# A change to a kernel

A Trainium2 kernel in raw Bass. Each change is traced through the code before it is run; then its result is given, and at the end why.

## The inputs

From the reference program:

~~~python
D_MODEL = 1024
BATCH = 1
SEQ = 256
DEPTH = 2
MEM_LEN = 256
HEAD_DIM = 64
N_SELF_HEADS = 12
N_KV_HEADS_SWA = 3
N_CROSS_HEADS = 4
SWA_WINDOW = 128
BLOCK = 128
ROPE_THETA = 10000.0
D_FF = 3584
N_EXPERTS = 8
TOP_K = 2
RMS_EPS = 1e-6
N_MIXERS = 2
MAX_START = 4096
SELF_W = N_SELF_HEADS * HEAD_DIM
KV_W_SWA = N_KV_HEADS_SWA * HEAD_DIM
CROSS_W = N_CROSS_HEADS * HEAD_DIM
IN_W_SWA = SELF_W + 2 * KV_W_SWA + CROSS_W
IN_W_SB = 3 * SELF_W + CROSS_W
MIX_W = SELF_W + CROSS_W
kernel_name = "hybrid_swa_stickbreak_memx_moe"
_drawn_inputs = setup_inputs
def setup_inputs(seed: int = 0) -> dict:
    key = jax.random.key(seed)
    ks = jax.random.split(key, 32)
    f32 = jnp.float32
    def nrm(k, shape, fan_in):
        return jax.random.normal(k, shape, f32) * (fan_in ** -0.5)
    def gain(k):
        return 1.0 + 0.05 * jax.random.normal(k, (D_MODEL,), f32)
    x = jax.random.normal(ks[0], (BATCH, SEQ, D_MODEL), f32)
    mem = jax.random.normal(ks[1], (BATCH, MEM_LEN, D_MODEL), f32)
    start = jax.random.randint(ks[2], (BATCH, 1), 0, MAX_START, dtype=jnp.int32)
    positions = start + jnp.arange(SEQ, dtype=jnp.int32)[None, :]
    return {
        "x": x,
        "mem": mem,
        "positions": positions,
        "l0_attn_pre_g": gain(ks[3]),
        "l0_mem_g": gain(ks[4]),
        "l0_w_in": nrm(ks[5], (D_MODEL, IN_W_SWA), D_MODEL),
        "l0_w_mem_kv": nrm(ks[6], (D_MODEL, 2 * CROSS_W), D_MODEL),
        "l0_sinks": 0.5 * jax.random.normal(ks[7], (N_SELF_HEADS,), f32),
        "l0_w_out": nrm(ks[8], (MIX_W, D_MODEL), MIX_W),
        "l0_attn_post_g": gain(ks[9]),
        "l0_ffn_pre_g": gain(ks[10]),
        "l0_w_gate": nrm(ks[11], (D_MODEL, D_FF), D_MODEL),
        "l0_w_up": nrm(ks[12], (D_MODEL, D_FF), D_MODEL),
        "l0_w_down": nrm(ks[13], (D_FF, D_MODEL), D_FF),
        "l0_ffn_post_g": gain(ks[14]),
        "l1_attn_pre_g": gain(ks[15]),
        "l1_mem_g": gain(ks[16]),
        "l1_w_in": nrm(ks[17], (D_MODEL, IN_W_SB), D_MODEL),
        "l1_w_mem_kv": nrm(ks[18], (D_MODEL, 2 * CROSS_W), D_MODEL),
        "l1_w_out": nrm(ks[19], (MIX_W, D_MODEL), MIX_W),
        "l1_attn_post_g": gain(ks[20]),
        "l1_ffn_pre_g": gain(ks[21]),
        "l1_w_router": nrm(ks[22], (D_MODEL, N_EXPERTS), D_MODEL),
        "l1_w_gate": nrm(ks[23], (N_EXPERTS, D_MODEL, D_FF), D_MODEL),
        "l1_w_up": nrm(ks[24], (N_EXPERTS, D_MODEL, D_FF), D_MODEL),
        "l1_w_down": nrm(ks[25], (N_EXPERTS, D_FF, D_MODEL), D_FF),
        "l1_ffn_post_g": gain(ks[26]),
    }
def setup_inputs(seed=0):
    import zlib
    import numpy as np
    out = dict(_drawn_inputs(seed))
    spreads = {}
    factors = {'l1_mem_g': 8.0}
    for name, (base, spread) in spreads.items():
        noise = np.random.default_rng([zlib.crc32(name.encode()), seed]).standard_normal(out[name].shape)
        drawn = base * np.exp(spread * noise) if base else spread * noise
        out[name] = __import__('jax').numpy.asarray(drawn.astype(out[name].dtype))
    for name, factor in factors.items():
        out[name] = (out[name] * factor).astype(out[name].dtype)
    return out
~~~

## The kernel

This version passes the check below. Parts that the changes do not touch are left out, as marked.

~~~python
from contextlib import ExitStack
import concourse.bass as bass
from concourse import mybir
P = 128
D = 1024
KD = D // P
S = 256
NT = S // P
HD = 64
NH = 12
NKV = 3
NC = 4
# ... lines 13 to 79 left out
        self.at = {}
# ... lines 81 to 83 left out
        self.at[label] = (bank, n + 1)
        return self.drained[bank], n
    def full(self, label):
        bank, n = self.at[label]
        return self.filled[bank], n
    def empty(self, label):
        bank, n = self.at[label]
# ... lines 91 to 95 left out
def trunk(nc, t):
    with ExitStack() as ctx:
# ... lines 98 to 134 left out
        before = work[:, P:2 * P]
# ... lines 136 to 158 left out
        sums = sb("sums", [P, NE])
# ... lines 160 to 190 left out
        psum = ctx.enter_context(nc.psum_tensor("psum", [P, 8, 512], F32))
# ... lines 192 to 252 left out
        def bank(b, lo=0, hi=512):
# ... lines 254 to 383 left out
        def cut1_cols(i):
            h = PW // 2
            return {CUT1 - 2: slice(0, h), CUT1 - 1: slice(h, PW)}.get(i, slice(0, PW))
        def cut1_parts(i):
            return [x[:, CUT1_SLOT[i], cut1_cols(i)] for x in (w_hi, w_lo)]
        def mix1(k, cs):
            if k < 4:
                return x_hi[:, k, cs], x_lo[:, k, cs]
            r = slice((k - 4) % 2 * S + (cs.start or 0), (k - 4) % 2 * S + (cs.stop or S))
            return h_hi[:, (k - 4) // 2, r], h_lo[:, (k - 4) // 2, r]
        def cut1_at(i, c):
            return [x.rearrange("p (c n) -> p c n", c=c) for x in cut1_parts(i)]
        block = ctx.enter_context(nc.Block())
        @block.tensor
        def _(pe):
            n_raw = [0]
            class Block:
                def __init__(self, w=FB, halves=range(2)):
                    self.n, self.w = n_raw[0], w
                    for half in halves:
                        self.landed(half)
                    n_raw[0] += 2
                def landed(self, half):
                    n = self.n + half
                    pe.wait_ge(raw_full[n % RAW], 16 * (n // RAW + 1))
                def at(self, k, lo, hi):
                    return raw_at(self.n + k // 4, 4, self.w)[:, k % 4, lo:hi]
                def done(self, label):
                    free_after[self.n] = free_after[self.n + 1] = bk.full(label)
            def begin(label, b):
                s, n = bk.fill(label, b)
                if n > 0:
                    pe.wait_ge(s, n)
            def end(ins, label):
                ins.then_inc(bk.full_sem(label), 1)
            def turn(norm, tag, banks, tiles=range(NT), src=xn):
                for tt in tiles:
                    pe.wait_ge(scaled, SCALED_COUNT[norm, tt])
                    for hf in range(2):
                        label = (tag, tt, hf)
                        begin(label, banks[2 * tt + hf])
                        for c in range(4):
                            k = 4 * hf + c
                            ins = pe.transpose(bank(banks[2 * tt + hf], c * P, (c + 1) * P),
                                               src[:, tt, k * P:(k + 1) * P], ident[:, :])
                        end(ins, label)
            def turned(tag, tt=None):
                for u in range(NT):
                    if tt in (None, u):
                        for hf in range(2):
                            pe.wait_ge(*bk.empty((tag, u, hf)))
            n_used = [0]
            def turn_memory(tt):
                pe.wait_ge(mem_in[tt], 16)
                for hf in range(2):
                    label = ("mem0T", tt, hf)
                    begin(label, 2 * tt + hf)
                    for c in range(4):
                        k = 4 * hf + c
                        ins = pe.transpose(bank(2 * tt + hf, c * P, (c + 1) * P), memb[:, tt, k * P:(k + 1) * P],
                                           ident[:, :])
                    end(ins, label)
            def memory_rows(w, tt, ks):
                label = ("kv0", tt)
                for k in ks:
                    if k == 0:
                        begin(label, 6 + tt)
                        pe.wait_ge(kv_first_in, 16)
                    if k % 4 == 0:
                        pe.wait_ge(*bk.empty(("mem0T", tt, k // 4)))
                    if k in (2, 4):
                        w.landed(k // 4)
                    ins = pe.matmul(bank(6 + tt), memT[:, k, tt * P:(tt + 1) * P], w.at(k, 0, 512),
                                    start=(k == 0), stop=(k == KD - 1))
                    if k == 3:
                        ins.then_inc(used, 1)
                        n_used[0] += 1
                        free_after[w.n] = (used, n_used[0])
                    if k == KD - 1:
                        end(ins, label)
                        free_after[w.n + 1] = bk.full(label)
            def turn_memory_keys(b):
                begin(("kmT", 0), b)
                for tt in range(NT):
                    pe.wait_ge(*bk.empty(("kv0", tt)))
                    for c in range(2):
                        ins = pe.transpose(bank(b, c * S + tt * P, c * S + (tt + 1) * P),
                                           km_rows[:, tt, c * P:(c + 1) * P], ident[:, :])
                end(ins, ("kmT", 0))
            def thrice(out, x, w, first, last):
                pe.matmul(out, x[0], w[0], start=first, stop=False, skip_group_check=True)
                pe.matmul(out, x[0], w[1], start=False, stop=False, skip_group_check=True)
                return pe.matmul(out, x[1], w[0], start=False, stop=last, skip_group_check=True)
            def wait_cut0(i):
                pe.wait_ge(lo_ok, i + 1)
            def in_block(tag, banks, i, half):
                wait_cut0(i + half)
                w = [y.rearrange("p (c n) -> p c n", c=4) for y in cut0_parts(i + half)]
                for tt in range(NT):
                    label = ("in", tag, tt)
                    if half == 0:
                        begin(label, banks[tt])
                    for c in range(4):
                        k = 4 * half + c
                        ins = thrice(bank(banks[tt], 0, 384), [y[:, k, tt * P:(tt + 1) * P] for y in (x_hi, x_lo)],
                                     [y[:, c, :] for y in w], k == 0, k == KD - 1)
                    if half == 1:
                        end(ins, label)
                if half == 0:
                    ins.then_inc(used, 1)
                    n_used[0] += 1
                    cut0_free[i] = (used, n_used[0])
                else:
                    cut0_free[i + 1] = bk.full(("in", tag, NT - 1))
            def memory_queries(c):
                if c == 0:
                    begin(("qcT", 0), 7)
                for k in range(KD):
                    wait_cut0(6 + k // 4)
                    w = [y.rearrange("p (c n) -> p c n", c=4)[:, k % 4, c * P:(c + 1) * P]
                         for y in cut0_parts(6 + k // 4)]
                    ins = thrice(bank(7, c * S, (c + 1) * S), w, [y[:, k, :] for y in (x_hi, x_lo)],
                                 c == 0 and k == 0, k == KD - 1)
                if c == 1:
                    end(ins, ("qcT", 0))
                    cut0_free[6] = cut0_free[7] = bk.full(("qcT", 0))
            def turn_queries(tag, tt, b):
                pe.wait_ge(roped, ROPE.index((tag, tt)) + 1)
                label = ("qT", tag, tt)
                begin(label, b)
                for c in range(3):
                    ins = pe.transpose(bank(b, c * P, (c + 1) * P), rope_q[:, tt, c * P:(c + 1) * P], ident[:, :])
                end(ins, label)
            def turn_keys(tt, b):
                pe.wait_ge(roped, ROPE.index(("k", tt)) + 1)
                begin(("kT", tt), b)
                for g in range(NKV):
                    ins = pe.transpose(bank(b, g * P, (g + 1) * P),
                                       kdup[:, tt, g, :, :].rearrange("p u c -> p (u c)"), ident[:, :])
                end(ins, ("kT", tt))
            def scores(u, layer, i, tt, q, k, keys):
                lo, hi = keys
                masked = layer == 0 and i < NKV
                K = hi - lo
                for b in range(2):
                    begin(("s", u, b), 2 * (u % 2) + b)
                    if masked:
                        pe.matmul(bank(2 * (u % 2) + b, 0, 2 * K).rearrange("p (h k) -> p h k", h=2), ident_b[:, :],
                                  band_b[:, 2 * P - K:2 * P].unsqueeze(1).to_broadcast((P, 2, K)),
                                  start=True, stop=False, skip_group_check=True)
                for s2 in range(2):
                    for b in range(2):
                        r = slice(HD * b, HD * b + HD)
                        kc = k[r, i if layer == 0 and i < NKV else s2, lo:hi]
                        qc = q[r, (2 * i if i < NKV else 0) + s2, tt * P:(tt + 1) * P]
                        ins = pe.matmul(bank(2 * (u % 2) + b, s2 * K, (s2 + 1) * K), qc, kc,
                                        start=not masked, stop=True, skip_group_check=True)
                        if s2 == 1:
                            end(ins, ("s", u, b))
            def turn_probs(u, nk):
                pe.wait_ge(norm_ok, u + 1)
                for b in range(2):
                    begin(("pT", u, b), 4 + b)
                    for s2 in range(2):
                        for kt in range(nk):
                            ins = pe.transpose(bank(4 + b, (s2 * 2 + kt) * P, (s2 * 2 + kt + 1) * P),
                                               probs[:, u % 2, b, s2, kt * P:(kt + 1) * P], ident[:, :])
                    end(ins, ("pT", u, b))
            def weigh(u, i, nk, val, kt0, bb=None):
                bb = 6 + u % 2 if bb is None else bb
                begin(("o", u), bb)
                for b in range(2):
                    pe.wait_ge(*bk.empty(("pT", u, b)))
                for s2 in range(2):
                    for b in range(2):
                        h = (0 if i < NKV else 2 * s2 + b) * HD + (i * HD if i < NKV else 0)
                        for kt in range(nk):
                            ins = pe.matmul(psum[HD * b:HD * b + HD, bb, s2 * P:(s2 + 1) * P],
                                            val[:, kt0 + kt, h:h + HD], probsT(u)[:, b, s2, kt, :],
                                            start=(kt == 0), stop=(kt == nk - 1), skip_group_check=True)
# ... lines 564 to 582 left out
            def warm(n):
                for _ in range(n):
                    pe.matmul(bank(5, 0, P), ident[:, :], ident[:, :], start=True, stop=True, skip_group_check=True)
# ... lines 586 to 711 left out
                            n_used[0] += 1
                            cut_free[m] = (used, n_used[0])
            for b in range(NB):
                if b == 0:
                    for half in range(2):
                        pe.wait_ge(*bk.empty(("f0T", 0, half)))
                        gate_up("g", b, 0, [half])
                    gate_up("u", b, 0, [0], (0, 1))
                    turn(FPRE0, "f0T", (4, 5, 6, 7), [1])
                    gate_up("u", b, 0, [0], (2, 3))
                    for half in range(2):
                        pe.wait_ge(*bk.empty(("f0T", 1, half)))
                        gate_up("g", b, 1, [half])
                    gate_up("u", b, 1, [0])
                    gate_up("u", b, 0, [1])
                    gate_up("u", b, 1, [1])
                    continue
                gate_up("g", b, 0)
                turn_hidden(b - 1, 0)
                gate_up("g", b, 1)
                turn_hidden(b - 1, 1)
                gate_up("u", b, 0)
                gate_up("u", b, 1)
                if b >= 1:
                    down(b - 1, 0)
                    if b == NB - 1:
                        turn_hidden(b, 0)
                    down(b - 1, 1)
            turn_hidden(NB - 1, 1)
            turn(MEM1, "mem1T", (4, 5, 6, 7), src=memb)
            down(NB - 1, 0)
            down(NB - 1, 1)
            n_raw[0] = FFN0 + NPC
            turned("mem1T")
            def wait_cut1(i):
                pe.wait_ge(lo_ok, BASE1 + i + 1)
            def memory_rows1(tt, ks):
                for k in ks:
                    if k == 0:
                        begin(("kv1", tt), 4 + tt)
                    if k % 4 == 0:
                        wait_cut1(k // 4)
                    w = [y[:, k % 4, :] for y in cut1_at(k // 4, 4)]
                    ins = thrice(bank(4 + tt), [y[:, k, tt * P:(tt + 1) * P] for y in (memT_hi, memT_lo)], w,
                                 k == 0, k == KD - 1)
                if ks[-1] == KD - 1:
                    end(ins, ("kv1", tt))
                return ins
            memory_rows1(0, range(4))
            memory_rows1(1, range(4)).then_inc(used, 1)
            n_used[0] += 1
            cut1_free[0] = (used, n_used[0])
            turn(PRE1, "x1T", (0, 1, 2, 3), [0])
            for tt in range(NT):
                memory_rows1(tt, range(4, KD))
            cut1_free[1] = bk.full(("kv1", 1))
            turn(PRE1, "x1T", (0, 1, 2, 3), [1])
            turned("x1T", 0)
            def rows3(label, b, tt, i, lo, hi):
                begin(label, b)
                for k in range(KD):
                    if k % 4 == 0:
                        wait_cut1(i + k // 4)
                    w = [y[:, k % 4, lo:hi] for y in cut1_at(i + k // 4, 4)]
                    x = [y[:, k, tt * P:(tt + 1) * P] for y in (x_hi, x_lo)]
                    ins = thrice(bank(b, 0, hi - lo), x, w, k == 0, k == KD - 1)
                end(ins, label)
            def cols3(label, b, i, los, split):
                begin(label, b)
                for n, lo in enumerate(los):
                    for k in range(KD):
                        m, c = (i + k // split, k % split)
                        if c == 0:
                            wait_cut1(m)
                        w = [y[:, c, lo:lo + P] for y in cut1_at(m, split)]
                        ins = thrice(bank(b, n * S, (n + 1) * S), w, [y[:, k, :] for y in (x_hi, x_lo)],
                                     k == 0, k == KD - 1)
                end(ins, label)
            HEAD_CUT = {("q", 2): 4, ("k", 2): 5, ("q", 0): 8, ("k", 0): 9, ("q", 1): 10, ("k", 1): 11}
            def head_cols_in(kind, g, b):
                i = HEAD_CUT[kind, g]
                cols3((kind, g), b, i, (0, 128), KD)
                cut1_free[i] = bk.full((kind, g))
            def stick_scores(p):
                for b in range(2):
                    bb = 2 * (p % 2) + b
                    begin(("z", p, b), bb)
                    pe.matmul(bank(bb).rearrange("p (n c) -> p n c", c=P)[:, 0:3:2, :], ident_b[:, :],
                              band_b[:, 0:P].unsqueeze(1).to_broadcast((P, 2, P)), start=True, stop=False,
                              skip_group_check=True)
                for b in range(2):
                    bb = 2 * (p % 2) + b
                    r = slice(HD * b, HD * b + HD)
                    pe.matmul(bank(bb, 0, 256), kT[r, p, 0:P], qT[r, p, :], start=False, stop=False,
                              skip_group_check=True)
                    ins = pe.matmul(bank(bb, 256, 384), kT[r, p, P:2 * P], qT[r, p, P:2 * P], start=False,
                                    stop=False, skip_group_check=True)
                    end(ins, ("z", p, b))
            def stick_sums(*pairs):
                for ok, part in ((soft_high, soft_hi), (soft_b, soft_lo)):
                    for p in pairs:
                        for b in range(2):
                            bb = 2 * (p % 2) + b
                            if ok is soft_high:
                                pe.wait_ge(soft_high, 2 * PAIR_COUNT[p] - 1 + b)
                                begin(("zc", p, b), bb)
                            elif b == 0:
                                pe.wait_ge(soft_b, PAIR_COUNT[p])
                            pe.matmul(bank(bb, P, 2 * P), ones_neg_r, part[:, p % 2, b, 256:384], start=False,
                                      stop=False, skip_group_check=True)
                            ins = pe.matmul(bank(bb, 0, 384), upper_r, part[:, p % 2, b, :], start=False,
                                            stop=ok is soft_b, skip_group_check=True)
                            if ok is soft_b:
                                end(ins, ("zc", p, b))
            def stick_weigh(p, bb):
                for b in range(2):
                    pe.wait_ge(*bk.empty(("zc", p, b)))
                begin(("os", p), bb)
                for b in range(2):
                    h = (2 * p + b) * HD
                    o = psum[HD * b:HD * b + HD, bb, :]
                    pe.matmul(o[:, 0:256], v[:, 0, h:h + HD], stick[:, p % 2, b, 0:256], start=True,
                              stop=False, skip_group_check=True)
                    ins = pe.matmul(o[:, P:2 * P], v[:, 1, h:h + HD], stick[:, p % 2, b, 256:384],
                                    start=False, stop=True, skip_group_check=True)
                end(ins, ("os", p))
            def drained_all(*labels):
                for label in labels:
                    pe.wait_ge(*bk.empty(label))
            rows3(("v1b", 0), 6, 0, 2, 0, 256)
            turned("x1T", 1)
            cols3(("qcT", 1), 4, 2, (256, 384), 4)
            begin(("kmT", 1), 5)
            for tt in range(NT):
                for c in range(2):
                    ins = pe.transpose(bank(5, c * S + tt * P, c * S + (tt + 1) * P),
                                       km_rows1[:, tt, c * P:(c + 1) * P], ident[:, :])
            end(ins, ("kmT", 1))
            rows3(("v1b", 1), 7, 1, 2, 0, 256)
            cut1_free[2] = cut1_free[3] = bk.full(("v1b", 1))
            drained_all(("qcT", 1), ("kmT", 1))
            for u, layer, g, tt, q, k, keys, val, kt0 in UNITS1:
                scores(u, layer, g, tt, q, k, keys)
            head_cols_in("q", 2, 6)
            head_cols_in("k", 2, 7)
            for u, layer, g, tt, q, k, keys, val, kt0 in UNITS1:
                turn_probs(u, MEM // P)
            drained_all(("q", 2), ("k", 2))
            stick_scores(4)
            stick_scores(5)
            for tt in range(NT):
                rows3(("v1a", tt), 6 + tt, tt, 6, 0, 512)
            cut1_free[6] = cut1_free[7] = bk.full(("v1a", 1))
            for u, layer, g, tt, q, k, keys, val, kt0 in UNITS1:
                weigh(u, g, MEM // P, val, kt0, 4 + u % 2)
            stick_sums(4, 5)
            head_cols_in("q", 0, 6)
            head_cols_in("k", 0, 7)
            drained_all(("v1b", 0), ("v1b", 1))
            stick_weigh(4, 4)
            stick_weigh(5, 5)
            drained_all(("q", 0), ("k", 0))
            stick_scores(0)
            stick_scores(1)
            head_cols_in("q", 1, 6)
            stick_sums(0, 1)
            head_cols_in("k", 1, 7)
            drained_all(("v1a", 0), ("v1a", 1))
            stick_weigh(0, 4)
            stick_weigh(1, 5)
            drained_all(("q", 1), ("k", 1))
            stick_scores(2)
            stick_scores(3)
            def mix_part1(tt, hf, ks):
                label = ("mix", 1, tt, hf)
                if tt == 0 and ks[0] == 0:
                    begin(label, MIX1[tt] + hf)
                for k in ks:
                    if k < 6 or hf == 0:
                        i, c = 12 + 2 * (k // 4) + hf, k % 4
                    else:
                        i, c = CUT1 - 1, k % 2
                    wait_cut1(i)
                    w = cut1_at(i, 2 if i >= CUT1 - 2 else 4)
                    ins = thrice(bank(MIX1[tt] + hf), mix1(k, slice(tt * P, (tt + 1) * P)),
                                 [y[:, c, :] for y in w], k == (0, 4)[tt], k == 3)
                return ins
            drained_all(*[("o", u[0]) for u in UNITS1], ("os", 4), ("os", 5), ("os", 0), ("os", 1))
            def mix_late(tt):
                drained_all(("os", 2), ("os", 3))
                for hf in range(2):
                    end(mix_part1(tt, hf, (2, 3)), ("mix", 1, tt, hf))
                    cut1_free[12 + hf] = bk.full(("mix", 1, tt, hf))
            begin(("mix", 1, 1, 0), MIX1[1])
            for hf in range(2):
                mix_part1(0, hf, (0, 1))
            mix_part1(0, 0, (4, 5, 6, 7))
            ins = mix_part1(1, 0, (4, 5, 6, 7))
            ins.then_inc(used, 1)
            n_used[0] += 1
            cut1_free[14] = (used, n_used[0])
            stick_sums(2, 3)
            for k in (4, 6):
                mix_part1(0, 1, (k, k + 1))
            stick_weigh(2, 0)
            stick_weigh(3, 1)
            begin(("mix", 1, 1, 1), MIX1[1] + 1)
            for k in (4, 6):
                ins = mix_part1(1, 1, (k, k + 1))
            ins.then_inc(used, 1)
            n_used[0] += 1
            cut1_free[15] = (used, n_used[0])
            mix_late(0)
            for hf in range(2):
                mix_part1(1, hf, (0, 1))
            mix_late(1)
            def keep_running(n):
                pe.wait_ge(drained[1], bk.count[1])
                for _ in range(n):
                    pe.matmul(bank(1), h_hi[:, 0, 0:P], h_hi[:, 1, :],
                              start=True, stop=True, skip_group_check=True)
            def router_part(tt, b, half):
                pe.wait_ge(*bk.empty(("f1T", tt, half)))
                if half == 0:
                    begin(("parts", tt), b)
                for q in range(QUAD):
                    k = 4 * half + q
                    ins = pe.matmul(psum[G * q:G * q + G, b, 0:P], wr4[:, k, :, :].rearrange("p r e -> p (r e)"),
                                    xT[:, k, tt * P:(tt + 1) * P], start=(half == 0), stop=(half == 1),
                                    skip_group_check=True)
                if half == 1:
                    end(ins, ("parts", tt))
            def router_rows(tt, b):
                pe.wait_ge(*bk.empty(("parts", tt)))
                begin(("logits", tt), b)
                end(pe.matmul(bank(b, 0, NE), part_logits[:, tt, :], sums[:, :], start=True, stop=True),
                    ("logits", tt))
            def turn_rows(tt, hf, b):
                if (tt, hf) == (1, 0):
                    pe.wait_ge(half_added, 1)
                else:
                    pe.wait_ge(added, 5 + tt)
                label = ("f1T", tt, hf)
                begin(label, b)
                for c in range(4):
                    k = 4 * hf + c
                    ins = pe.transpose(bank(b, c * P, (c + 1) * P), hres[:, tt, k * P:(k + 1) * P], ident[:, :])
                end(ins, label)
            for hf in range(2):
                turn_rows(0, hf, 2 + hf)
            keep_running(3)
# ... lines 963 to 997 left out
            def expert_job(j, last, second_half=None):
# ... lines 999 to 1002 left out
                def expert_cols(kind, blk, second_half=None):
                    w = FB_E[blk] // QUAD
                    b0 = 0 if kind == "g" else NGRP
                    for k in range(KD):
# ... lines 1007 to 1009 left out
                        for g in range(NGRP):
                            for c in range(QUAD):
                                ins = pe.matmul(psum[G * c:G * c + G, b0 + g, 0:w], picked[:, g, k, :],
                                                x[:, w * c:w * c + w], start=(k == 0), stop=(k == KD - 1),
                                                skip_group_check=True)
                        ins.then_inc(eaten, 1)
                def expert_down(blk):
# ... lines 1017 to 1019 left out
                    for i in range(n):
                        x = landed("d", blk, i).rearrange("p (c n) -> p c n", c=2)
                        first, final = blk == 0 and i == 0, blk == 1 and i == n - 1
                        for c in range(2):
                            for q, (hf, g) in enumerate(((0, 0), (0, 1), (0, 2), (1, 0))):
                                pe.matmul(psum[G * q:G * q + G, 6, :], h[:, g, 2 * i + c, :],
                                          x[:, c, hf * 512:(hf + 1) * 512], start=(first and c == 0),
                                          stop=(final and c == 1), skip_group_check=True)
                        for q, (g, c) in enumerate(((1, 0), (2, 0), (1, 1), (2, 1))):
                            ins = pe.matmul(psum[G * q:G * q + G, 7, :], h[:, g, 2 * i + c, :], x[:, c, 512:1024],
                                            start=first, stop=final, skip_group_check=True)
# ... lines 1031 to 1049 left out
                if last:
                    turn_last()
                expert_down(1)
                if not last:
                    return
                pe.wait_ge(pickT_ok, 1)
                pe.matmul(bank(1), ident[:, :], hid_e[:, 0:512], start=True, stop=True, skip_group_check=True)
                pe.wait_ge(below_ok, NT)
                def own(n, part, tt):
                    b, hf = ((0, 0), (0, 1), (1, 1))[n]
                    return pe.matmul(bank(2 + 2 * tt + hf), pickT[:, n, tt, :], part[:, b, :],
                                     start=False, stop=False, skip_group_check=True)
# ... lines 1062 to 1083 left out
        def _(act):
# ... lines 1085 to 1295 left out
            def stick_out(p):
                raise_part(("os", p), mix1(p, slice(0, S))[0], bank(bk.at["os", p][0], 0, 256))
# ... lines 1298 to 1350 left out
            def square_half(n, tt, hf, src, ok):
                cs = slice(hf * 512, (hf + 1) * 512)
# ... lines 1353 to 1369 left out
            for hf in range(2):
                cs = slice(hf * KD // 2, (hf + 1) * KD // 2)
# ... lines 1372 to 1385 left out
            def expert_job(j, last):
# ... lines 1387 to 1395 left out
                if last:
# ... lines 1397 to 1438 left out
        def _(dve):
# ... lines 1440 to 1530 left out
            def lower_turned(tag, tt):
                for hf in range(2):
                    label = (tag, tt, hf)
                    part = (slice(None), slice(4 * hf, 4 * hf + 4), slice(tt * P, (tt + 1) * P))
# ... lines 1535 to 1547 left out
            def gain_turned(tt, hf):
                label = ("mem0T", tt, hf)
                dve.wait_ge(*bk.full(label))
                ks = slice(4 * hf, 4 * hf + 4)
# ... lines 1552 to 1636 left out
            for i, (kind, b, half) in enumerate(pieces):
# ... lines 1638 to 1641 left out
                if (kind, b, half) == ("d", NB - 1, 0):
                    for u in range(NT):
                        for hf in range(2):
                            label = ("mem1T", u, hf)
                            part = (slice(None), slice(4 * hf, 4 * hf + 4), slice(u * P, (u + 1) * P))
# ... lines 1647 to 1701 left out
            def stick_low(p):
                hi, lo = mix1(p, slice(0, S))
# ... lines 1704 to 1758 left out
            halves = [slice(hf * D // 2, (hf + 1) * D // 2) for hf in range(2)]
# ... lines 1760 to 1838 left out
            def expert_job(j, last):
# ... lines 1840 to 1854 left out
                if not last:
# ... lines 1856 to 1859 left out
                if last:
# ... lines 1861 to 1890 left out
            def end_gain(tt, hf):
# ... lines 1892 to 1895 left out
                cs = slice(hf * 512, (hf + 1) * 512)
# ... lines 1897 to 1911 left out
        def _(pool):
# ... lines 1913 to 1924 left out
            def inverse_rms(norm, tt):
                x = rstd[:, norm, tt:tt + 1]
                if (norm, tt) in BY_HALVES:
                    n, first, second = BY_HALVES[norm, tt]
                    pool.wait_ge(*first)
# ... lines 1930 to 1936 left out
            BY_HALVES = {(FPOST1, 0): (0, (end_squared, 1), (end_squared, 2)),
# ... lines 1938 to 1976 left out
            def expert_rows():
# ... lines 1978 to 2003 left out
                for tt in range(NT):
                    for c, x in enumerate((pick_last, pick_at)):
                        for b, lo, hi, first in LAST_SLOTS:
                            ins = pool.tensor_scalar(x[:, b, tt, lo:hi], iota_s[:, first:first + hi - lo],
# ... lines 2008 to 2165 left out
~~~

## The check

Each version is built for the chip and then run in the instruction-level simulator with its race detector on. The run must end, and the outputs must be finite and agree with the reference within bounds. A version can fail by a data race, a semaphore race, a deadlock, NaN or inf, wrong values, a read of memory that it has not written, or a refusal by the build. The simulator fills memory that was never written with NaN and refuses most reads of bytes that still belong to an earlier tile. The race detector takes semaphore waits and drains, with what follows from them, as order. Queue order serves between TensorE's matmuls and transposes, except in the row-tile case below; on another engine it does not order a compute instruction's write after an earlier compute instruction's read, whatever the distance. It also counts as data races, when nothing orders them, two engines on one PSUM bank and 32-partition quadrant, reads included; two matmuls from different row tiles of one tiling mode into one bank and quadrant; and two Pool instructions in which different Q7 cores both read or both write the same 16 partitions, the cores being counted from each operand's start partition. A wait on an engine's compute instruction covers its earlier compute instructions. Most reads of SBUF or PSUM bytes last written under another tensor's name are refused, padding included.

## Change 1, to the kernel above

~~~diff
--- before.py
+++ after.py
@@ -471,9 +471,12 @@
                                            km_rows[:, tt, c * P:(c + 1) * P], ident[:, :])
                 end(ins, ("kmT", 0))
             def thrice(out, x, w, first, last):
-                pe.matmul(out, x[0], w[0], start=first, stop=False, skip_group_check=True)
-                pe.matmul(out, x[0], w[1], start=False, stop=False, skip_group_check=True)
-                return pe.matmul(out, x[1], w[0], start=False, stop=last, skip_group_check=True)
+                for i, n in ((0, 0), (0, 1), (1, 0)):
+                    for c in range(2):
+                        r = slice(64 * c, 64 * c + 64)
+                        ins = pe.matmul(out, x[i][r], w[n][r], start=first and n == 0 and i == 0 and c == 0, stop=last and i == 1 and c == 1,
+                                        skip_group_check=True)
+                return ins
             def wait_cut0(i):
                 pe.wait_ge(lo_ok, i + 1)
             def in_block(tag, banks, i, half):
~~~

### Trace

1. The single hunk rewrites `thrice`. Each of its three full-height matmuls (K = 128 partitions) becomes two matmuls with K = 64, on partitions 0-63 and 64-127 of the same operands, all into the same `out`. `start` goes to the first of the six only, and `stop` to the last only. No semaphore, buffer or shape of `out` changes. Callers include `in_block`, `memory_queries`, `memory_rows1`, `rows3`, `cols3` and `mix_part1`.

2. Do the operands slice legally? `x[i][r]` indexes the first dimension of an access pattern such as `x_hi[:, k, tt*P:(tt+1)*P]`, shape [128, 128]. With `r = slice(0, 64)` and `slice(64, 128)` it gives [64, 128] at start partitions 0 and 64. `w[n][r]` for `y[:, c, :]` gives [64, 384] in `in_block`. In `memory_queries` the roles swap: x is the weight slice [128, 128] and w is `y[:, k, :]`, [128, 256]. Both sides of each matmul start on the same partition, so the contraction is legal. The passing `scores` already uses `r = slice(HD*b, HD*b+HD)` on `q` and `k`.

3. Is the arithmetic whole? The loop order (0,0), (0,1), (1,0) gives x0w0, x0w1, x1w0, each as the sum over partitions 0-63 and 64-127. That equals the old sum except for fp32 rounding order. The loop variable `n` and the inner `c` are local to `thrice`, so the caller's `c` is untouched.

4. Are the start flags right? For `first=True`, only i=0, n=0, c=0 starts. The following c=1 matmul has the same output footprint, with bits set by the first, and accumulates. In `memory_queries`, `first` is `c == 0 and k == 0`; for c=1 columns 256-511 find clear bits at their first matmul and overwrite, then accumulate. That remains correct for numerical accumulation. In `cols3`, n=1 starts again after columns 0-255 are complete, clearing only bits.

5. Which array tiles do these matmuls occupy? The row position comes from where the operands start in SBUF, per the Trainium skill's "TensorE: Matmul & The Clock Gate". With K=64 at partition 0, the row tile is rows 0-63; at partition 64, it is rows 64-127. The output spans 128 partitions starting at 0, so the column tile covers all four quadrants. Thus c=0 and c=1 are two different row tiles of one tiling mode (64 rows by 128 columns).

6. Does anything separate them? For `in_block("...", banks, 0, 0)`, tt=0, k=0: matmul 1 uses rows 0-63 into `bank(banks[0], 0, 384)`; matmul 2 uses rows 64-127 into that same bank, same 384 columns, quadrants 0-3. `thrice` has no `wait_ge` and no `then_inc` between them. The callers increment only on the returned instruction, after all six. The third matmul, c=0 again, follows c=1 in turn, so the pattern repeats 3 times per k, 24 per eight-k group.

7. Does TensorE queue order suffice? The Trainium skill's "PSUM — Partial Sum Buffer" says different row tiles cannot access one PSUM bank at the same time, that software must synchronise, and that it raises error 1004 at four or more fp32 columns. The check states the same exception: queue order serves except across row tiles, and two matmuls from different row tiles of one tiling mode into one bank and quadrant count as a data race. Here 384 columns are written by both.

8. Does the passing code contain a counterexample? In `scores`, b=0 reads rows 0-63 into bank `2*(u%2)` and b=1 reads rows 64-127 into bank `2*(u%2)+1`: different banks. `stick_scores` likewise separates `bb = 2*(p%2)+b`. In `scores` a masked bank has a full-height matmul and then a half-height one, which is a different tiling mode rather than two row tiles of one mode. So the existing code keeps each row tile to its own bank, while the new code does not.

9. Could something fail earlier? The build is not given any illegal shape: partitions 0 and 64 are permitted starts, and operand dtypes are unchanged. Semaphore counts stay the same, since each caller attaches at most one increment to the returned `ins`. The last matmul returned is c=1 of x1w0. Whether its completion covers the c=0 stream matters only beyond the race already found. No deadlock or unwritten read appears.

10. Weighing: the sums, flags, shapes and counts all close. The conflict between the row tile 0-63 and 64-127 matmuls into one bank and quadrants has no wait on any schedule and occurs at the first `thrice` call. The forecast is a data race on a PSUM bank.

Verdict before the run: it fails with a data race (chance of passing: 4 in 100).

### Result

The version failed with a data race.

~~~text
PsumBankConflict: PSUM bank conflict (core 0): PE WRITE(psum) and the earlier PE WRITE(psum) both use PSUM bank 4, partitions 0-31, and nothing orders them: the earlier instruction is PE instruction #57 and engine PE is only synchronized with PE instructions through #54. PSUM collision: two Tensor Engine matmuls from different row tiles (stationary operands at SBUF partitions 0 and 64, tiling mode 64x128) write the same PSUM bank quadrant (partitions 0-127 and 0-127) without ordering. The PE array runs different row tiles of one tiling mode concurrently; on trn2 this is NRT error 1004 (PSUM_COLLISION) at 4 or more fp32 columns per matmul and silently wrong sums at 1-2 columns.
Prior Instruction I-134 :  PE Matmult wait:S[bank4_drained]>=1 out=[dt.float32@psum_set+2048:[[4096, 128], [1, 384]]] in=[dt.float32r@w_hi_set:[[6144, 64], [1, 384]], dt.float32r@x_hi_set:[[2048, 64], [1, 128]]] start_tensor_calc=True stop_tensor_calc=False tile_size=(64, 128) tile_position=(0, 0) 
Current Instruction I-135 :  PE Matmult out=[dt.float32@psum_set+2048:[[4096, 128], [1, 384]]] in=[dt.float32r@w_hi_set+393216:[[6144, 64], [1, 384]], dt.float32r@x_hi_set+131072:[[2048, 64], [1, 128]]] start_tensor_calc=False stop_tensor_calc=False tile_size=(64, 128) tile_position=(64, 0) 
~~~

## Trying a fix

Steps 6 and 7 found this fault. The message's prior I-134 is the c=0 matmul at `tile_position=(0, 0)` and I-135 the c=1 matmul at (64, 0), both on bank 4 and 384 columns. PE is synchronized only through #54, before #57. A completion wait or an explicit drain can separate the row tiles.

~~~diff
--- before.py
+++ after.py
@@ -471,10 +471,17 @@
                                            km_rows[:, tt, c * P:(c + 1) * P], ident[:, :])
                 end(ins, ("kmT", 0))
+            row_turn = [0]
             def thrice(out, x, w, first, last):
-                for i, n in ((0, 0), (0, 1), (1, 0)):
-                    for c in range(2):
-                        r = slice(64 * c, 64 * c + 64)
-                        ins = pe.matmul(out, x[i][r], w[n][r], start=first and n == 0 and i == 0 and c == 0, stop=last and i == 1 and c == 1,
-                                        skip_group_check=True)
+                for part in range(2):
+                    c = (row_turn[0] + part) % 2
+                    r = slice(64 * c, 64 * c + 64)
+                    for i, n in ((0, 0), (0, 1), (1, 0)):
+                        ins = pe.matmul(out, x[i][r], w[n][r], start=first and part == 0 and n == 0 and i == 0,
+                                        stop=last and part == 1 and i == 1, skip_group_check=True)
+                    if part == 0:
+                        ins.then_inc(used, 1)
+                        n_used[0] += 1
+                        pe.wait_ge(used, n_used[0])
+                row_turn[0] += 1
                 return ins
             def wait_cut0(i):
~~~

Each call finishes one row tile before crossing to the other, and the next call begins on the tile where the last ended, so every crossing has a wait. The returned matmul stays free for the caller's increment. The risk is `used`: its extra increments go through `n_used`, so recorded counts shift together, but a left-out fixed count or a limit on the semaphore value would break. Both seem unlikely. Chance of passing: 85 in 100.

The patched version passed the check.

The run confirms the ordering: each `thrice` call crosses row tiles once, behind a wait on `used`, and the next call starts on the tile where the last ended. No left-out fixed count broke. The patch cures the fault and keeps the K=64 split, giving up overlap between the two row tiles inside `thrice`. The pass proves nothing of a chip, where the patched version was not run.

## Why change 1 failed

The deciding rule stands in the check and in the Trainium skill's "PSUM — Partial Sum Buffer": TensorE queue order does not protect two row tiles of one tiling mode that write one bank and quadrant. Before the change every matmul in `thrice` was full height, on one row tile, so queue order was enough. The message gives error 1004 on trn2 for such a pair at 4 or more fp32 columns per matmul.

The trace in hindsight. The forecast was right. Steps 5 to 7 decided it, and they hold. Three pairs per k and 24 over eight k recount correctly, and `memory_queries` does pass `first` as `c == 0 and k == 0`. Step 8 holds for `scores` and `stick_scores`, where each row half has its own bank. The result settles step 9's question of an earlier failure, since the build accepted operands at partitions 0 and 64. Step 9's doubt about the last increment is answered by the check: a wait on an engine's compute instruction covers its earlier compute instructions. Such a wait after the six matmuls orders other work behind the pair but does not order the pair itself; the patched version puts its wait between the halves.

To carry over. When a change splits a matmul's contraction into partition ranges, read the row tile from each operand's start partition and check that tiles of one mode write different banks or quadrants, or are ordered by a semaphore wait or a drain; accumulation in queue order does not serve there.
